# A change to a kernel

A Trainium2 kernel in Tile for eight cores. Each change is traced through the code before it is run; then its result is given, and at the end why.

## The reference

~~~python
import math
import jax, jax.numpy as jnp
from jax import lax
import numpy as np
D_MODEL = 1024
BATCH = 1
SEQ = 256
DEPTH = 2
CHUNK = 64
Q_BLOCK = 128
PLE_DIM = 256
MIX_WIDTH = D_MODEL // 2
POOL_WINDOWS = (2, 4, 8, 16)
POOL_GROUPS = len(POOL_WINDOWS)
POOL_GROUP_DIM = MIX_WIDTH // POOL_GROUPS
CONV_WIDTH = 3
ATTN_HEADS = 4
ATTN_HEAD_DIM = MIX_WIDTH // (2 * ATTN_HEADS)
ATTN_V_DIM = 2 * ATTN_HEAD_DIM
ATTN_QK_WIDTH = ATTN_HEADS * 2 * ATTN_HEAD_DIM
ATTN_V_WIDTH = ATTN_HEADS * ATTN_V_DIM
N_BRANCHES = 3
D_IN = 4 * MIX_WIDTH + 2 * ATTN_QK_WIDTH + ATTN_V_WIDTH + N_BRANCHES * D_MODEL
D_FF = 4 * D_MODEL
EPS = 1e-6
NEG_INF = -1e30
kernel_name = 'hybrid_pool_conv_diffattn_block'
def rms_norm(x, g):
    xf = x.astype(jnp.float32)
    y = xf * lax.rsqrt(jnp.mean(xf * xf, axis=-1, keepdims=True) + EPS)
    return (y * g.astype(jnp.float32)).astype(x.dtype)
def multiscale_pool(a, w, scale):
    b_, s_, _ = a.shape
    af = a.astype(jnp.float32).reshape(b_, s_, POOL_GROUPS, POOL_GROUP_DIM)
    cs = jnp.cumsum(af, axis=1)
    t = jnp.arange(s_)
    outs = []
    for g, win in enumerate(POOL_WINDOWS):
        csg = cs[:, :, g]
        prev = jnp.pad(csg, ((0, 0), (win, 0), (0, 0)))[:, :s_]
        cnt = jnp.minimum(t + 1, win).astype(jnp.float32)[None, :, None]
        outs.append((csg - prev) / cnt - af[:, :, g])
    pooled = jnp.stack(outs, axis=2)
    mixed = jnp.einsum('bsgc,gcd->bsgd', pooled, w.astype(jnp.float32))
    return (mixed.reshape(b_, s_, MIX_WIDTH) * scale.astype(jnp.float32)).astype(a.dtype)
def causal_depthwise_conv(z, w):
    c = z.shape[-1]
    return lax.conv_general_dilated(
        z, w[:, None, :].astype(z.dtype), window_strides=(1,),
        padding=[(CONV_WIDTH - 1, 0)], dimension_numbers=('NWC', 'WIO', 'NWC'),
        feature_group_count=c)
def diff_attention(q1, q2, k1, k2, v, lam):
    b_, s_, h_, d_ = q1.shape
    dv = v.shape[-1]
    nb = s_ // Q_BLOCK
    scale = d_ ** -0.5
    k1, k2, v = (t.transpose(0, 2, 1, 3) for t in (k1, k2, v))
    def to_blocks(q):
        return q.reshape(b_, nb, Q_BLOCK, h_, d_).transpose(1, 0, 3, 2, 4)
    key_chunk = jnp.arange(s_) // CHUNK
    def one_block(args):
        qb1, qb2, bi = args
        q_chunk = (bi * Q_BLOCK + jnp.arange(Q_BLOCK)) // CHUNK
        mask = key_chunk[None, :] <= q_chunk[:, None]
        def probs(q, k):
            s = jnp.einsum('bhqd,bhkd->bhqk', q, k).astype(jnp.float32) * scale
            return jax.nn.softmax(jnp.where(mask, s, NEG_INF), axis=-1)
        att = probs(qb1, k1) - lam * probs(qb2, k2)
        return jnp.einsum('bhqk,bhkd->bhqd', att.astype(v.dtype), v)
    out = lax.map(one_block, (to_blocks(q1), to_blocks(q2), jnp.arange(nb)))
    return out.transpose(1, 0, 3, 2, 4).reshape(b_, s_, h_, dv)
def setup_float32(seed: int = 0) -> dict:
    key = jax.random.key(0)
    ks = jax.random.split(key, 24)
    nrm = lambda k, shape, s: jax.random.normal(k, shape, jnp.float32) * s
    gain = lambda k, shape: 1.0 + 0.1 * jax.random.normal(k, shape, jnp.float32)
    L = DEPTH
    return {
        'x': nrm(ks[0], (BATCH, SEQ, D_MODEL), 1.0),
        'p': nrm(ks[1], (DEPTH, BATCH, SEQ, PLE_DIM), 1.0),
        'norm_mix_g': gain(ks[2], (L, D_MODEL)),
        'w_in': nrm(ks[3], (L, D_MODEL, D_IN), D_MODEL ** -0.5),
        'pool_w': nrm(ks[4], (L, POOL_GROUPS, POOL_GROUP_DIM, POOL_GROUP_DIM), POOL_GROUP_DIM ** -0.5),
        'pool_scale': gain(ks[5], (L, MIX_WIDTH)),
        'conv_w': nrm(ks[6], (L, CONV_WIDTH, MIX_WIDTH), CONV_WIDTH ** -0.5),
        'q_norm_g': gain(ks[7], (L, ATTN_HEAD_DIM)),
        'k_norm_g': gain(ks[8], (L, ATTN_HEAD_DIM)),
        'lam_q1': nrm(ks[9], (L, ATTN_HEAD_DIM), 0.1),
        'lam_k1': nrm(ks[10], (L, ATTN_HEAD_DIM), 0.1),
        'lam_q2': nrm(ks[11], (L, ATTN_HEAD_DIM), 0.1),
        'lam_k2': nrm(ks[12], (L, ATTN_HEAD_DIM), 0.1),
        'sub_norm_g': gain(ks[13], (L, ATTN_V_DIM)),
        'w_pool_out': nrm(ks[14], (L, MIX_WIDTH, D_MODEL), MIX_WIDTH ** -0.5),
        'w_conv_out': nrm(ks[15], (L, MIX_WIDTH, D_MODEL), MIX_WIDTH ** -0.5),
        'w_attn_out': nrm(ks[16], (L, ATTN_V_WIDTH, D_MODEL), ATTN_V_WIDTH ** -0.5),
        'w_o': nrm(ks[17], (L, D_MODEL, D_MODEL), D_MODEL ** -0.5),
        'norm_mlp_g': gain(ks[18], (L, D_MODEL)),
        'w_up': nrm(ks[19], (L, D_MODEL, D_FF), D_MODEL ** -0.5),
        'w_down': nrm(ks[20], (L, D_FF, D_MODEL), D_FF ** -0.5),
        'norm_ple_g': gain(ks[21], (L, D_MODEL)),
        'w_ple_gate': nrm(ks[22], (L, D_MODEL, D_MODEL), D_MODEL ** -0.5),
        'w_ple_proj': nrm(ks[23], (L, PLE_DIM, D_MODEL), PLE_DIM ** -0.5),
    }
def reference_float32(x, p, norm_mix_g, w_in, pool_w, pool_scale, conv_w, q_norm_g, k_norm_g,
              lam_q1, lam_k1, lam_q2, lam_k2, sub_norm_g, w_pool_out, w_conv_out,
              w_attn_out, w_o, norm_mlp_g, w_up, w_down, norm_ple_g, w_ple_gate, w_ple_proj):
    b_, s_, _ = x.shape
    sizes = [MIX_WIDTH, MIX_WIDTH, MIX_WIDTH, MIX_WIDTH,
             ATTN_QK_WIDTH, ATTN_QK_WIDTH, ATTN_V_WIDTH]
    split_at = [int(c) for c in np.cumsum(sizes)]
    h = x
    for i in range(DEPTH):
        u = rms_norm(h, norm_mix_g[i])
        proj = u @ w_in[i]
        a_in, c_x, c_b, c_c, q, k, v, gates = jnp.split(proj, split_at, axis=-1)
        y_a = multiscale_pool(a_in, pool_w[i], pool_scale[i])
        y_b = c_b * causal_depthwise_conv(c_c * c_x, conv_w[i])
        q = q.reshape(b_, s_, ATTN_HEADS, 2, ATTN_HEAD_DIM)
        k = k.reshape(b_, s_, ATTN_HEADS, 2, ATTN_HEAD_DIM)
        v = v.reshape(b_, s_, ATTN_HEADS, ATTN_V_DIM)
        q1 = rms_norm(q[..., 0, :], q_norm_g[i])
        q2 = rms_norm(q[..., 1, :], q_norm_g[i])
        k1 = rms_norm(k[..., 0, :], k_norm_g[i])
        k2 = rms_norm(k[..., 1, :], k_norm_g[i])
        lam_init = 0.8 - 0.6 * math.exp(-0.3 * i)
        lam = (jnp.exp(jnp.sum(lam_q1[i].astype(jnp.float32) * lam_k1[i].astype(jnp.float32)))
               - jnp.exp(jnp.sum(lam_q2[i].astype(jnp.float32) * lam_k2[i].astype(jnp.float32)))
               + lam_init)
        o = diff_attention(q1, q2, k1, k2, v, lam)
        o = rms_norm(o, sub_norm_g[i]) * (1.0 - lam_init)
        y_c = o.reshape(b_, s_, ATTN_V_WIDTH)
        g_a, g_b, g_c = jnp.split(jax.nn.sigmoid(gates), N_BRANCHES, axis=-1)
        merged = (g_a * (y_a @ w_pool_out[i])
                  + g_b * (y_b @ w_conv_out[i])
                  + g_c * (y_c @ w_attn_out[i]))
        h = h + merged @ w_o[i]
        m = rms_norm(h, norm_mlp_g[i])
        h = h + jnp.square(jax.nn.relu(m @ w_up[i])) @ w_down[i]
        e = rms_norm(h, norm_ple_g[i])
        h = h + jax.nn.sigmoid(e @ w_ple_gate[i]) * (p[i] @ w_ple_proj[i])
    return h
_drawn_inputs = setup_float32
def setup_float32(seed=0):
    import zlib
    import numpy as np
    out = dict(_drawn_inputs(seed))
    spreads = {}
    factors = {'lam_q1': 6.337, 'lam_q2': 4.043, 'norm_ple_g': 3.686}
    for name, (base, spread) in spreads.items():
        noise = np.random.default_rng([zlib.crc32(name.encode()), seed]).standard_normal(out[name].shape)
        drawn = base * np.exp(spread * noise) if base else spread * noise
        out[name] = __import__('jax').numpy.asarray(drawn.astype(out[name].dtype))
    for name, factor in factors.items():
        out[name] = (out[name] * factor).astype(out[name].dtype)
    return out
def setup_inputs():
    return {k: jnp.asarray(v).astype(jnp.bfloat16) for k, v in setup_float32(0).items()}
def reference(**inputs):
    out = reference_float32(**{k: v.astype(jnp.float32) for k, v in inputs.items()})
    return jax.tree.map(lambda v: v.astype(jnp.bfloat16), out)
~~~

## The kernel

This version passes the check below.

~~~python
import math
import ml_dtypes
import numpy as np
import concourse.bass as bass
from concourse import mybir
BF = mybir.dt.bfloat16
F32 = mybir.dt.float32
ACTF = mybir.ActivationFunctionType
OP = mybir.AluOpType
AX = mybir.AxisListType
ALL = ("core_a", "core_b", "hbm")
PAIRS = ("core_a", "core_b")
GROUPS = [list(range(8))]
EPS = 1e-6
WIN = (2, 4, 8, 16)
def input_shard_spec():
    return {
        "x": (None, None, ALL),
        "norm_mix_g": (None, ALL),
        "norm_mlp_g": (None, ALL),
        "norm_ple_g": (None, ALL),
        "conv_w": (None, None, PAIRS),
        "w_pool_out": (None, None, ALL),
        "w_conv_out": (None, None, ALL),
        "w_attn_out": (None, None, ALL),
        "w_o": (None, None, ALL),
        "w_up": (None, None, ALL),
        "w_down": (None, ALL, None),
        "w_ple_gate": (None, None, ALL),
        "w_ple_proj": (None, None, ALL),
    }
def _tables():
    bf = ml_dtypes.bfloat16
    shared = np.zeros((128, 128 + 128 + 256), np.float32)
    shared[:, 0:128] = np.eye(128)
    shared[0:64, 128:192] = 1.0 / 64
    shared[64:128, 192:256] = 1.0 / 64
    for c in range(4):
        for k in range(256):
            if k // 64 > c:
                shared[c, 256 + k] = -1e30
    per_core = np.zeros((8, 128, 384), np.float32)
    for pid in range(8):
        win, j = WIN[pid // 2], pid % 2
        m = np.zeros((256, 128), np.float32)
        for q in range(128):
            t = 128 * j + q
            cnt = min(t + 1, win)
            m[max(0, t - win + 1) : t + 1, q] = 1.0 / cnt
            m[t, q] -= 1.0
            per_core[pid, t // 64, 256 + q] = 1.0
        per_core[pid, :, 0:128] = m[0:128]
        per_core[pid, :, 128:256] = m[128:256]
    return shared.astype(bf), per_core.astype(bf)
def kernel(tc, ins, outs):
    nc = tc.nc
    pid = nc.partition_id()
    blk = pid // 2
    half = pid % 2
    shared_np, per_core_np = _tables()
    shared_d = nc.inline_tensor(shared_np, name="tab_shared")
    core_d = nc.inline_tensor(per_core_np, name="tab_core")
    with (
        tc.sbuf_pool(name="wts", bufs=1) as wp,
        tc.sbuf_pool(name="act", bufs=1) as ap,
        tc.psum_pool(name="ps", bufs=8) as pp,
    ):
        def ps(shape, dtype=F32):
            return pp.tile(shape, dtype, tag="ps", name="ps")
        def mm(out, pairs):
            n = len(pairs)
            for i, (a, b) in enumerate(pairs):
                nc.tensor.matmul(out, a, b, start=(i == 0), stop=(i == n - 1))
        def act(out, in_, f, **kw):
            return nc.scalar.activation(out, in_, f, **kw)
        V = nc.vector
        xs = wp.tile([128, 2, 128], BF, name="xs")
        nc.sync.dma_start(out=xs[:], in_=ins["x"][0].rearrange("(t p) c -> p t c", p=128))
        tabs = wp.tile([128, 512], BF, name="tabs")
        nc.scalar.dma_start(out=tabs[:], in_=shared_d[:, :])
        ident = tabs[:, 0:128]
        bd64 = tabs[:, 128:256]
        neg = tabs[:, 256:512]
        tabc = wp.tile([128, 384], BF, name="tabc")
        rows = wp.tile([34, 128], BF, name="rows")
        V.memset(rows[:], 0.0)
        R = {}
        at = 0
        def row_load(name, src, n, c0=0, width=128):
            nonlocal at
            nc.scalar.dma_start(out=rows[at : at + n, c0 : c0 + width], in_=src)
            R.setdefault(name, at)
            at += n
        row_load("mix", ins["norm_mix_g"][:, :], 2)
        row_load("mlp", ins["norm_mlp_g"][:, :], 2)
        row_load("ple", ins["norm_ple_g"][:, :], 2)
        row_load("qn", ins["q_norm_g"][:, :], 2, 0, 64)
        at -= 2
        row_load("qn", ins["q_norm_g"][:, :], 2, 64, 64)
        row_load("kn", ins["k_norm_g"][:, :], 2, 0, 64)
        at -= 2
        row_load("kn", ins["k_norm_g"][:, :], 2, 64, 64)
        row_load("pools", ins["pool_scale"].rearrange("l (g c) -> (l g) c", c=128), 8)
        row_load("conv", ins["conv_w"].rearrange("l k c -> (l k) c"), 6)
        row_load("sub", ins["sub_norm_g"][:, :], 2)
        row_load("lq1", ins["lam_q1"][:, :], 2, 0, 64)
        row_load("lq2", ins["lam_q2"][:, :], 2, 0, 64)
        row_load("lk1", ins["lam_k1"][:, :], 2, 0, 64)
        row_load("lk2", ins["lam_k2"][:, :], 2, 0, 64)
        W = [{} for _ in range(2)]
        C = dict(k=0, v=1, a=2, q=3, cx=4, cc=5, cb=6, g=7)
        base = dict(a=0, cx=512, cb=1024, cc=1536, q=2048, k=2560, v=3072)
        for l in range(2):
            w = W[l]
            w["in"] = wp.tile([128, 8, 1280], BF, name=f"w_in{l}")
            for nm in ("pool", "conv", "attn"):
                w[nm] = wp.tile([128, 4, 128], BF, name=f"w_{nm}{l}")
            w["pw"] = wp.tile([128, 4, 128], BF, name=f"pw{l}")
            w["o"] = wp.tile([128, 8, 128], BF, name=f"w_o{l}")
            w["up"] = wp.tile([128, 8, 512], BF, name=f"w_up{l}")
            w["down"] = wp.tile([128, 4, 1024], BF, name=f"w_down{l}")
            w["gate"] = wp.tile([128, 8, 128], BF, name=f"w_gate{l}")
            w["proj"] = wp.tile([128, 2, 128], BF, name=f"w_proj{l}")
            w["p"] = wp.tile([128, 2, 256], BF, name=f"p{l}")
        def load_layer(l):
            w = W[l]
            win = ins["w_in"][l].rearrange("(k p) c -> p k c", p=128)
            for nm in ("k", "v", "a", "q", "cx", "cc", "cb"):
                nc.sync.dma_start(
                    out=w["in"][:, :, C[nm] * 128 : C[nm] * 128 + 128],
                    in_=win[:, :, bass.ds(blk * 128 + base[nm], 128)],
                )
            for b in range(3):
                nc.sync.dma_start(
                    out=w["in"][:, :, 896 + b * 128 : 1024 + b * 128],
                    in_=win[:, :, bass.ds(pid * 128 + (3584 + b * 1024), 128)],
                )
            if l == 0:
                nc.sync.dma_start(out=tabc[:], in_=core_d[bass.ds(pid, 1)].rearrange("o p c -> p (o c)"))
            nc.sync.dma_start(out=w["pw"][:], in_=ins["pool_w"][l].rearrange("g c d -> c g d"))
            for nm in ("pool", "conv", "attn"):
                nc.sync.dma_start(out=w[nm][:], in_=ins[f"w_{nm}_out"][l].rearrange("(k p) c -> p k c", p=128))
            nc.sync.dma_start(out=w["o"][:], in_=ins["w_o"][l].rearrange("(k p) c -> p k c", p=128))
            nc.sync.dma_start(out=w["up"][:], in_=ins["w_up"][l].rearrange("(k p) c -> p k c", p=128))
            nc.sync.dma_start(out=w["down"][:], in_=ins["w_down"][l].rearrange("(k p) c -> p k c", p=128))
            nc.sync.dma_start(out=w["gate"][:], in_=ins["w_ple_gate"][l].rearrange("(k p) c -> p k c", p=128))
            nc.sync.dma_start(out=w["proj"][:], in_=ins["w_ple_proj"][l].rearrange("(k p) c -> p k c", p=128))
            nc.sync.dma_start(out=w["p"][:], in_=ins["p"][l, 0].rearrange("(t p) c -> p t c", p=128))
        load_layer(0)
        load_layer(1)
        ones = ap.tile([128, 128], BF, name="ones")
        V.memset(ones[:], 1.0)
        onesf = ap.tile([128, 128], F32, name="onesf")
        V.memset(onesf[:], 1.0)
        ones128 = ap.tile([128, 128], BF, name="ones128")
        V.memset(ones128[:], 1.0 / 128)
        epst = ap.tile([128, 1], F32, name="epst")
        V.memset(epst[:], EPS)
        HX = [ap.tile([128, 8, 258], BF, name=f"hx{l}") for l in range(2)]
        H1 = [ap.tile([128, 8, 256], BF, name=f"h1_{l}") for l in range(2)]
        H2 = [ap.tile([128, 8, 256], BF, name=f"h2_{l}") for l in range(2)]
        SQ = {n: ap.tile([128, 256], BF, name=f"sq_{n}") for n in ("x0", "x1", "h1_0", "h1_1", "h2_0", "h2_1")}
        YP = [ap.tile([128, 8, 2, 128], BF, name=f"yp{l}") for l in range(2)]
        YC = [ap.tile([128, 8, 128], BF, name=f"yc{l}") for l in range(2)]
        MG = [ap.tile([128, 8, 256], BF, name="mgall")] * 2
        RS = [ap.tile([128, 8, 256], BF, name=f"rs{l}") for l in range(2)]
        FIN = ap.tile([128, 2, 8, 128], BF, name="fin")
        for l in range(2):
            V.memset(HX[l][:, :, 0:2], 0.0)
        for t in SQ.values():
            V.memset(t[:], 0.0)
        shared = [t[:] for t in (*HX, *H1, *H2, *SQ.values(), *YP, *YC, MG[0], *RS, FIN)]
        with tc.collective(replica_groups=GROUPS, shared_outs=shared, sems=21) as cx:
            sem_it = iter(cx.sems)
            def gather(dst, src, pattern, kind="repeat"):
                s = next(sem_it)
                inc = cx.remote_dma_broadcast_einops(dst, src, remote_sem=s, **{kind: pattern})
                cx.wait_inc(s, inc, acquire=[dst])
            def send_ssq(name, h):
                sq = ap.tile([128, 256], BF, name="hsq")
                act(sq[:], h, ACTF.Square)
                sp = ps([128, 256])
                mm(sp[:], [(ones[:], sq[:])])
                row = ap.tile([1, 256], BF, name=f"ssq_row_{name}")
                act(row[:], sp[0:1, :], ACTF.Copy)
                gather(SQ[name][0:8, :], row[:], "R p f -> S (R p) f")
            def log_ms(name):
                sp = ps([128, 256])
                mm(sp[:], [(ones[:], SQ[name][:])])
                lg = ap.tile([128, 256], F32, name="lg")
                act(lg[:], sp[:], ACTF.Ln, scale=1.0 / 1024, bias=epst[:])
                return lg
            def rstd_col(name, scale=1.0):
                cp = ps([128, 2])
                for t in range(2):
                    mm(cp[:, t : t + 1], [(SQ[name][:, t * 128 : t * 128 + 128], ones[:, 0:1])])
                lc = ap.tile([128, 2], F32, name="lc")
                act(lc[:], cp[:], ACTF.Ln, scale=1.0 / 1024, bias=epst[:])
                rc = ap.tile([128, 2], F32, name=f"rc_{name}")
                act(rc[:], lc[:], ACTF.Exp, scale=-0.5)
                if scale != 1.0:
                    V.tensor_scalar(rc[:], rc[:], scale, None, OP.mult)
                return rc
            vp = ps([128, 34], BF)
            nc.tensor.transpose(vp[:], rows[:], ident[0:34, 0:34])
            vec = ap.tile([128, 34], F32, name="vec")
            V.tensor_copy(vec[:], vp[:])
            def col(name, i=0):
                return vec[:, R[name] + i : R[name] + i + 1]
            xp = ps([128, 256], BF)
            for t in range(2):
                nc.tensor.transpose(xp[:, t * 128 : t * 128 + 128], xs[:, t, :], ident)
            hg0 = ap.tile([128, 256], BF, name="hg0")
            V.tensor_scalar(hg0[:], xp[:], col("mix", 0), None, OP.mult)
            gather(HX[0][:, :, 2:258], hg0[:], "R p f -> S p R f")
            hres = ap.tile([128, 256], F32, name="hres_in")
            V.tensor_copy(hres[:], xp[:])
            send_ssq("x0", hres[:])
            prod = ap.tile([128, 4], F32, name="prod")
            V.tensor_tensor(prod[:], vec[:, R["lq1"] : R["lq1"] + 4], vec[:, R["lk1"] : R["lk1"] + 4], OP.mult)
            lp = ps([128, 4])
            mm(lp[:], [(onesf[:], prod[:])])
            lam_e = ap.tile([128, 4], F32, name="lam_e")
            act(lam_e[:], lp[:], ACTF.Exp)
            nlam = ap.tile([128, 2], F32, name="nlam")
            V.tensor_tensor(nlam[:], lam_e[:, 2:4], lam_e[:, 0:2], OP.subtract)
            gq = ap.tile([128, 2, 2], F32, name="gq")
            bd64f = ap.tile([128, 2], F32, name="bd64f")
            for s in range(2):
                V.tensor_copy(bd64f[:, s : s + 1], bd64[:, s * 64 : s * 64 + 1])
            for l in range(2):
                for s in range(2):
                    V.tensor_scalar(gq[:, l, s : s + 1], col("qn", l), bd64f[:, s : s + 1], 8.0, OP.mult, OP.mult)
            gs = ap.tile([128, 2], F32, name="gs")
            for l in range(2):
                li = 0.8 - 0.6 * math.exp(-0.3 * l)
                V.tensor_scalar(nlam[:, l : l + 1], nlam[:, l : l + 1], -li, None, OP.add)
                V.tensor_scalar(gs[:, l : l + 1], col("sub", l), 1.0 - li, None, OP.mult)
            def prep_layer(l):
                w = W[l]
                pt = ps([128, 4, 128], BF)
                for g in range(4):
                    nc.tensor.transpose(pt[:, g, :], w["pw"][:, g, :], ident)
                pwt = ap.tile([128, 4, 128], BF, name=f"pwt{l}")
                for g in range(4):
                    V.tensor_scalar(pwt[:, g, :], pt[:, g, :], col("pools", l * 4 + g), None, OP.mult)
                fp = ps([128, 4, 128])
                for g in range(4):
                    mm(fp[:, g, :], [(pwt[:, g, :], w["pool"][:, g, :])])
                w["F"] = ap.tile([128, 4, 128], BF, name=f"F{l}")
                V.tensor_copy(w["F"][:], fp[:])
                w["dg"] = ap.tile([128, 3, 128], BF, name=f"dg{l}")
                for k in range(3):
                    V.tensor_scalar(w["dg"][:, k, :], ident, col("conv", l * 3 + k), None, OP.mult)
            def prep_ple(l):
                w = W[l]
                tp = ps([128, 2, 256], BF)
                for k in range(2):
                    for t in range(2):
                        nc.tensor.transpose(tp[:, k, t * 128 : t * 128 + 128], w["p"][:, t, k * 128 : k * 128 + 128], ident)
                pT = ap.tile([128, 2, 256], BF, name=f"pT{l}")
                V.tensor_copy(pT[:], tp[:])
                qp = ps([128, 256])
                if l == 0:
                    mm(qp[:], [(w["proj"][:, k, :], pT[:, k, :]) for k in range(2)])
                else:
                    for t in range(2):
                        mm(qp[:, t * 128 : t * 128 + 128], [(pT[:, k, t * 128 : t * 128 + 128], w["proj"][:, k, :]) for k in range(2)])
                w["pp"] = ap.tile([128, 256], F32, name=f"pp{l}")
                act(w["pp"][:], qp[:], ACTF.Copy)
            for l in range(2):
                w = W[l]
                win = w["in"]
                hx = HX[l]
                def wcol(nm, k, n=128):
                    return win[:, k, C[nm] * 128 : C[nm] * 128 + n]
                hmy = ap.tile([128, 8, 130], BF, name="hmy")
                V.tensor_copy(hmy[:], hx[:, :, bass.ds(half * 128, 130)])
                kp = ps([128, 256])
                mm(kp[:], [(wcol("k", k), hx[:, k, 2:258]) for k in range(8)])
                qp = ps([128, 128])
                mm(qp[:], [(wcol("q", k), hmy[:, k, 2:130]) for k in range(8)])
                lg = log_ms(f"x{l}")
                rb = ap.tile([128, 258], F32, name="rb")
                V.memset(rb[:, 0:2], 0.0)
                act(rb[:, 2:258], lg[:], ACTF.Exp, scale=-0.5)
                rc = rstd_col(f"x{l}")
                rmy = ap.tile([128, 130], F32, name="rmy")
                V.tensor_copy(rmy[:], rb[:, bass.ds(half * 128, 130)])
                rmy2 = ap.tile([128, 130], F32, name="rmy2")
                V.tensor_tensor(rmy2[:], rmy[:], rmy[:], OP.mult)
                qk = ap.tile([128, 384], F32, name="qk")
                V.tensor_tensor(qk[:, 0:256], kp[:], rb[:, 2:258], OP.mult)
                V.tensor_tensor(qk[:, 256:384], qp[:], rmy[:, 2:130], OP.mult)
                sqk = ap.tile([128, 384], BF, name="sqk")
                act(sqk[:], qk[:], ACTF.Square)
                vap = [ps([128, 256]) for _ in range(2)]
                va = ap.tile([128, 2, 256], BF, name="va")
                for t in range(2):
                    mm(vap[t][:], [(hx[:, k, 2 + t * 128 : 130 + t * 128], wcol("v", k, 256)) for k in range(8)])
                nqk = ps([128, 384])
                mm(nqk[:], [(bd64, sqk[:])])
                lqk = ap.tile([128, 384], F32, name="lqk")
                act(lqk[:], nqk[:], ACTF.Ln, bias=epst[:])
                rqk = ap.tile([128, 384], F32, name="rqk")
                act(rqk[:], lqk[:], ACTF.Exp, scale=-0.5)
                for t in range(2):
                    act(va[:, t, :], vap[t][:], ACTF.Copy, scale=rc[:, t : t + 1])
                qkn = ap.tile([128, 512], BF, name="qkn")
                V.scalar_tensor_tensor(qkn[:, 0:256], qk[:, 0:256], col("kn", l), rqk[:, 0:256], OP.mult, OP.mult)
                for s in range(2):
                    V.scalar_tensor_tensor(qkn[:, 256 + s * 128 : 384 + s * 128], qk[:, 256:384], gq[:, l, s : s + 1], rqk[:, 256:384], OP.mult, OP.mult)
                sp = ps([128, 2, 256])
                for s in range(2):
                    mm(sp[:, s, :], [(tabc[:, 256:384], neg), (qkn[:, 256 + s * 128 : 384 + s * 128], qkn[:, 0:256])])
                nmx = ap.tile([128, 2], F32, name="nmx")
                V.tensor_reduce(nmx[:], sp[:], AX.X, OP.max, negate=True)
                pr = ap.tile([128, 2, 256], BF, name="pr")
                sums = ap.tile([128, 2], F32, name="sums")
                for s in range(2):
                    act(pr[:, s, :], sp[:, s, :], ACTF.Exp, bias=nmx[:, s : s + 1], accum_out=sums[:, s : s + 1])
                cxp = ps([128, 130])
                mm(cxp[:], [(wcol("cx", k), hmy[:, k, :]) for k in range(8)])
                ccp = ps([128, 130])
                mm(ccp[:], [(wcol("cc", k), hmy[:, k, :]) for k in range(8)])
                cbp = ps([128, 128])
                mm(cbp[:], [(wcol("cb", k), hmy[:, k, 2:130]) for k in range(8)])
                t1 = ap.tile([128, 130], F32, name="t1")
                V.tensor_tensor(t1[:], cxp[:], rmy2[:], OP.mult)
                z = ap.tile([128, 130], BF, name="z")
                V.tensor_tensor(z[:], ccp[:], t1[:], OP.mult)
                cb = ap.tile([128, 128], F32, name="cb")
                V.tensor_tensor(cb[:], cbp[:], rmy[:, 2:130], OP.mult)
                if l == 0:
                    prep_layer(0)
                cvp = ps([128, 128])
                mm(cvp[:], [(w["dg"][:, k, :], z[:, k : k + 128]) for k in range(3)])
                ypc = ap.tile([128, 2, 128], BF, name="ypc")
                V.tensor_tensor(ypc[:, 1, :], cvp[:], cb[:], OP.mult)
                plp = ps([128, 128])
                mm(plp[:], [(va[:, t, 128:256], tabc[:, t * 128 : t * 128 + 128]) for t in range(2)])
                act(ypc[:, 0, :], plp[:], ACTF.Copy)
                gather(YP[l][:], ypc[:], "R p b f -> S p R b f")
                rs = ap.tile([128, 2], F32, name="rs_")
                V.reciprocal(rs[:], sums[:])
                V.tensor_scalar(rs[:, 1:2], rs[:, 1:2], nlam[:, l : l + 1], None, OP.mult)
                p2 = ap.tile([128, 256], BF, name="p2")
                V.tensor_scalar(p2[:], pr[:, 1, :], rs[:, 1:2], None, OP.mult)
                att = ap.tile([128, 256], BF, name="att")
                V.scalar_tensor_tensor(att[:], pr[:, 0, :], rs[:, 0:1], p2[:], OP.mult, OP.add)
                tp = ps([128, 2, 128], BF)
                for t in range(2):
                    nc.tensor.transpose(tp[:, t, :], att[:, t * 128 : t * 128 + 128], ident)
                attT = ap.tile([128, 2, 128], BF, name="attT")
                V.tensor_copy(attT[:], tp[:])
                op_ = ps([128, 128])
                mm(op_[:], [(va[:, t, 0:128], attT[:, t, :]) for t in range(2)])
                sqo = ap.tile([128, 128], BF, name="sqo")
                act(sqo[:], op_[:], ACTF.Square)
                nop_ = ps([128, 128])
                mm(nop_[:], [(ones128[:], sqo[:])])
                lo = ap.tile([128, 128], F32, name="lo")
                act(lo[:], nop_[:], ACTF.Ln, bias=epst[:])
                ro = ap.tile([128, 128], F32, name="ro")
                act(ro[:], lo[:], ACTF.Exp, scale=-0.5)
                yc = ap.tile([128, 128], BF, name="yc")
                V.scalar_tensor_tensor(yc[:], op_[:], gs[:, l : l + 1], ro[:], OP.mult, OP.mult)
                gather(YC[l][:], yc[:], "R p f -> S p R f")
                gt = ap.tile([128, 3, 256], F32, name="gt")
                for b in range(3):
                    gp = ps([128, 256])
                    mm(gp[:], [(win[:, k, 896 + b * 128 : 1024 + b * 128], hx[:, k, 2:258]) for k in range(8)])
                    V.tensor_tensor(gt[:, b, :], gp[:], rb[:, 2:258], OP.mult)
                act(gt[:], gt[:], ACTF.Exp, scale=-1.0)
                V.tensor_scalar(gt[:], gt[:], 1.0, None, OP.add)
                V.reciprocal(gt[:], gt[:])
                prep_ple(l)
                def yv(t, b, i):
                    if b is None:
                        return t[:, 2 * i : 2 * i + 2, :]
                    return t[:, 2 * i : 2 * i + 2, b, :]
                m0 = ps([128, 256])
                mm(m0[:], [(w["F"][:, i, :], yv(YP[l], 0, i)) for i in range(4)])
                m1 = ps([128, 256])
                mm(m1[:], [(w["conv"][:, i, :], yv(YP[l], 1, i)) for i in range(4)])
                ma = ap.tile([128, 256], F32, name="ma")
                V.tensor_tensor(ma[:], m0[:], gt[:, 0, :], OP.mult)
                mb = ap.tile([128, 256], F32, name="mb")
                V.tensor_tensor(mb[:], m1[:], gt[:, 1, :], OP.mult)
                V.tensor_tensor(ma[:], ma[:], mb[:], OP.add)
                m2 = ps([128, 256])
                mm(m2[:], [(w["attn"][:, i, :], yv(YC[l], None, i)) for i in range(4)])
                mc = ap.tile([128, 256], F32, name="mc")
                V.tensor_tensor(mc[:], m2[:], gt[:, 2, :], OP.mult)
                mg = ap.tile([128, 256], BF, name="mg")
                V.tensor_tensor(mg[:], mc[:], ma[:], OP.add)
                gather(MG[l][:], mg[:], "R p f -> S p R f")
                hgm = ap.tile([128, 256], F32, name="hgm")
                V.tensor_scalar(hgm[:], hres[:], col("mlp", l), None, OP.mult)
                op1 = ps([128, 256])
                mm(op1[:], [(w["o"][:, k, :], MG[l][:, k, :]) for k in range(8)])
                hg1 = ap.tile([128, 256], BF, name="hg1")
                V.scalar_tensor_tensor(hg1[:], op1[:], col("mlp", l), hgm[:], OP.mult, OP.add)
                gather(H1[l][:], hg1[:], "R p f -> S p R f")
                h1 = ap.tile([128, 256], F32, name=f"h1r{l}")
                V.tensor_tensor(h1[:], op1[:], hres[:], OP.add)
                send_ssq(f"h1_{l}", h1[:])
                hid = ap.tile([128, 4, 256], BF, name="hid")
                for m in range(4):
                    up = ps([128, 256])
                    mm(up[:], [(w["up"][:, k, m * 128 : m * 128 + 128], H1[l][:, k, :]) for k in range(8)])
                    rl = ap.tile([128, 256], BF, name="rl", bufs=2)
                    act(rl[:], up[:], ACTF.Relu)
                    V.tensor_tensor(hid[:, m, :], rl[:], rl[:], OP.mult)
                lg1 = log_ms(f"h1_{l}")
                r2 = ap.tile([128, 256], F32, name="r2")
                act(r2[:], lg1[:], ACTF.Exp, scale=-1.0)
                dn = ap.tile([128, 8, 256], BF, name="dn")
                for m in range(8):
                    dp = ps([128, 256])
                    mm(dp[:], [(w["down"][:, k, m * 128 : m * 128 + 128], hid[:, k, :]) for k in range(4)])
                    if m % 2:
                        V.tensor_copy(dn[:, m, :], dp[:])
                    else:
                        act(dn[:, m, :], dp[:], ACTF.Copy)
                gather(RS[l][:], dn[:], "R p S f -> S p R f", kind="rearrange")
                if l == 0:
                    prep_layer(1)
                rp = ps([128, 256])
                mm(rp[:], [(ident, RS[l][:, r, :]) for r in range(8)])
                h2 = ap.tile([128, 256], F32, name=f"h2r{l}")
                V.tensor_tensor(h2[:], rp[:], r2[:], OP.mult)
                V.tensor_tensor(h2[:], h2[:], h1[:], OP.add)
                hg2 = ap.tile([128, 256], BF, name="hg2")
                V.tensor_scalar(hg2[:], h2[:], col("ple", l), None, OP.mult)
                gather(H2[l][:], hg2[:], "R p f -> S p R f")
                send_ssq(f"h2_{l}", h2[:])
                if l == 0:
                    gp = ps([128, 256])
                    mm(gp[:], [(w["gate"][:, k, :], H2[l][:, k, :]) for k in range(8)])
                    lg2 = log_ms(f"h2_{l}")
                    r3 = ap.tile([128, 256], F32, name="r3")
                    act(r3[:], lg2[:], ACTF.Exp, scale=-0.5)
                    e = ap.tile([128, 256], F32, name="e")
                    V.tensor_tensor(e[:], gp[:], r3[:], OP.mult)
                    act(e[:], e[:], ACTF.Exp, scale=-1.0)
                    V.tensor_scalar(e[:], e[:], 1.0, None, OP.add)
                    V.reciprocal(e[:], e[:])
                    V.tensor_tensor(e[:], e[:], w["pp"][:], OP.mult)
                    h3 = ap.tile([128, 256], F32, name="h3")
                    V.tensor_tensor(h3[:], e[:], h2[:], OP.add)
                    hg3 = ap.tile([128, 256], BF, name="hg3")
                    V.tensor_scalar(hg3[:], h3[:], col("mix", 1), None, OP.mult)
                    gather(HX[1][:, :, 2:258], hg3[:], "R p f -> S p R f")
                    send_ssq("x1", h3[:])
                    hres = h3
                else:
                    identf = ap.tile([128, 128], F32, name="identf")
                    V.tensor_copy(identf[:], ident)
                    h2t = ps([128, 256])
                    for t in range(2):
                        nc.tensor.transpose(h2t[:, t * 128 : t * 128 + 128], h2[:, t * 128 : t * 128 + 128], identf[:])
                    nrc = rstd_col(f"h2_{l}", -1.0)
                    gp = ps([128, 256])
                    e = ap.tile([128, 256], F32, name="e")
                    fin = ap.tile([128, 2, 128], BF, name="fin_mine")
                    for t in range(2):
                        sl = slice(t * 128, t * 128 + 128)
                        mm(gp[:, sl], [(H2[l][:, k, sl], w["gate"][:, k, :]) for k in range(8)])
                    for t in range(2):
                        sl = slice(t * 128, t * 128 + 128)
                        act(e[:, sl], gp[:, sl], ACTF.Exp, scale=nrc[:, t : t + 1])
                    V.tensor_scalar(e[:], e[:], 1.0, None, OP.add)
                    V.reciprocal(e[:], e[:])
                    V.tensor_tensor(e[:], e[:], w["pp"][:], OP.mult)
                    V.tensor_tensor(fin[:], e[:], h2t[:], OP.add)
                    gather(FIN[:], fin[:], "R p t c -> S p t R c")
            nc.sync.dma_start(
                out=outs[0][0].rearrange("(t p) c -> p t c", p=128),
                in_=FIN[:].rearrange("p t r c -> p t (r c)"),
            )
~~~

## The check

Each version is built for the chip and then run in the instruction-level simulator with its race detector on. The run must end, and the outputs must be finite and agree with the reference within bounds. A version can fail by a data race, a semaphore race, a deadlock, NaN or inf, wrong values, a read of memory that it has not written, or a refusal by the build. The simulator fills memory that was never written with NaN and refuses most reads of bytes that still belong to an earlier tile. Tile gives a tile its slot at its first write; tiles of one tag take their slots in the order in which the code first writes them, while other ready work may be reordered; a deadlock over slots is found when the kernel is built.

## Change 1, to the kernel above

~~~diff
--- before.py
+++ after.py
@@ -70,10 +70,34 @@
         def mm(out, pairs):
             n = len(pairs)
             for i, (a, b) in enumerate(pairs):
-                nc.tensor.matmul(out, a, b, start=(i == 0), stop=(i == n - 1))
+                r = nc.tensor.matmul(out, a, b, start=(i == 0), stop=(i == n - 1))
+                if i == 0:
+                    first = r
+            return first
         def act(out, in_, f, **kw):
             return nc.scalar.activation(out, in_, f, **kw)
         V = nc.vector
+        nc.scalar.preload_act_table_set("natural_log_exp_and_others")
+        def after(i, j):
+            tc.add_manual_dep(
+                i.ins,
+                j.ins.name,
+                mybir.DependencyInfo(mybir.DependencyClass.Sync, mybir.DependencyReason.DATA),
+                reason="pace the weight loads",
+            )
+        loads = []
+        def load(out, in_, gate=None):
+            d = nc.sync.dma_start(out=out, in_=in_)
+            if gate is not None:
+                after(d, gate)
+            if len(loads) >= 2:
+                after(d, loads[-2])
+            loads.append(d)
+        def sigmoid_from(t):
+            act(t, t, ACTF.Exp, scale=-1.0)
+            V.tensor_scalar(t, t, 1e18, None, OP.min)
+            act(t, t, ACTF.Ln, bias=1.0)
+            act(t, t, ACTF.Exp, scale=-1.0)
         xs = wp.tile([128, 2, 128], BF, name="xs")
         nc.sync.dma_start(out=xs[:], in_=ins["x"][0].rearrange("(t p) c -> p t c", p=128))
         tabs = wp.tile([128, 512], BF, name="tabs")
@@ -122,32 +146,40 @@
             w["gate"] = wp.tile([128, 8, 128], BF, name=f"w_gate{l}")
             w["proj"] = wp.tile([128, 2, 128], BF, name=f"w_proj{l}")
             w["p"] = wp.tile([128, 2, 256], BF, name=f"p{l}")
-        def load_layer(l):
+        def load_in(l, names, gate=None):
             w = W[l]
             win = ins["w_in"][l].rearrange("(k p) c -> p k c", p=128)
-            for nm in ("k", "v", "a", "q", "cx", "cc", "cb"):
-                nc.sync.dma_start(
-                    out=w["in"][:, :, C[nm] * 128 : C[nm] * 128 + 128],
-                    in_=win[:, :, bass.ds(blk * 128 + base[nm], 128)],
-                )
-            for b in range(3):
-                nc.sync.dma_start(
-                    out=w["in"][:, :, 896 + b * 128 : 1024 + b * 128],
-                    in_=win[:, :, bass.ds(pid * 128 + (3584 + b * 1024), 128)],
-                )
-            if l == 0:
-                nc.sync.dma_start(out=tabc[:], in_=core_d[bass.ds(pid, 1)].rearrange("o p c -> p (o c)"))
-            nc.sync.dma_start(out=w["pw"][:], in_=ins["pool_w"][l].rearrange("g c d -> c g d"))
+            for nm in names:
+                if nm[0] == "g":
+                    b = int(nm[1])
+                    load(w["in"][:, :, 896 + b * 128 : 1024 + b * 128], win[:, :, bass.ds(pid * 128 + (3584 + b * 1024), 128)], gate)
+                else:
+                    load(w["in"][:, :, C[nm] * 128 : C[nm] * 128 + 128], win[:, :, bass.ds(blk * 128 + base[nm], 128)], gate)
+        def load_out(l, gate=None):
+            w = W[l]
+            load(w["pw"][:], ins["pool_w"][l].rearrange("g c d -> c g d"), gate)
             for nm in ("pool", "conv", "attn"):
-                nc.sync.dma_start(out=w[nm][:], in_=ins[f"w_{nm}_out"][l].rearrange("(k p) c -> p k c", p=128))
-            nc.sync.dma_start(out=w["o"][:], in_=ins["w_o"][l].rearrange("(k p) c -> p k c", p=128))
-            nc.sync.dma_start(out=w["up"][:], in_=ins["w_up"][l].rearrange("(k p) c -> p k c", p=128))
-            nc.sync.dma_start(out=w["down"][:], in_=ins["w_down"][l].rearrange("(k p) c -> p k c", p=128))
-            nc.sync.dma_start(out=w["gate"][:], in_=ins["w_ple_gate"][l].rearrange("(k p) c -> p k c", p=128))
-            nc.sync.dma_start(out=w["proj"][:], in_=ins["w_ple_proj"][l].rearrange("(k p) c -> p k c", p=128))
-            nc.sync.dma_start(out=w["p"][:], in_=ins["p"][l, 0].rearrange("(t p) c -> p t c", p=128))
-        load_layer(0)
-        load_layer(1)
+                load(w[nm][:], ins[f"w_{nm}_out"][l].rearrange("(k p) c -> p k c", p=128), gate)
+        def load_o(l, gate=None):
+            load(W[l]["o"][:], ins["w_o"][l].rearrange("(k p) c -> p k c", p=128), gate)
+        def load_up(l, gate=None, parts=range(4)):
+            for q in parts:
+                load(W[l]["up"][:, 2 * q : 2 * q + 2, :], ins["w_up"][l].rearrange("(k p) c -> p k c", p=128)[:, 2 * q : 2 * q + 2, :], gate)
+        def load_down(l, gate=None):
+            for q in range(4):
+                load(W[l]["down"][:, q, :], ins["w_down"][l, q * 128 : q * 128 + 128, :], gate)
+        def load_ple(l, gate=None):
+            w = W[l]
+            load(w["gate"][:], ins["w_ple_gate"][l].rearrange("(k p) c -> p k c", p=128), gate)
+            load(w["proj"][:], ins["w_ple_proj"][l].rearrange("(k p) c -> p k c", p=128), gate)
+            load(w["p"][:], ins["p"][l, 0].rearrange("(t p) c -> p t c", p=128), gate)
+        nc.scalar.dma_start(out=tabc[:], in_=core_d[bass.ds(pid, 1)].rearrange("o p c -> p (o c)"))
+        load_in(0, ("k", "q", "v", "a", "cx", "cc", "cb", "g0", "g1", "g2"))
+        load_out(0)
+        load_o(0)
+        load_up(0)
+        load_down(0)
+        load_ple(0)
         ones = ap.tile([128, 128], BF, name="ones")
         V.memset(ones[:], 1.0)
         onesf = ap.tile([128, 128], F32, name="onesf")
@@ -249,9 +281,6 @@
                     mm(fp[:, g, :], [(pwt[:, g, :], w["pool"][:, g, :])])
                 w["F"] = ap.tile([128, 4, 128], BF, name=f"F{l}")
                 V.tensor_copy(w["F"][:], fp[:])
-                w["dg"] = ap.tile([128, 3, 128], BF, name=f"dg{l}")
-                for k in range(3):
-                    V.tensor_scalar(w["dg"][:, k, :], ident, col("conv", l * 3 + k), None, OP.mult)
             def prep_ple(l):
                 w = W[l]
                 tp = ps([128, 2, 256], BF)
@@ -272,12 +301,18 @@
                 w = W[l]
                 win = w["in"]
                 hx = HX[l]
+                w["dg"] = ap.tile([128, 3, 128], BF, name=f"dg{l}")
                 def wcol(nm, k, n=128):
                     return win[:, k, C[nm] * 128 : C[nm] * 128 + n]
                 hmy = ap.tile([128, 8, 130], BF, name="hmy")
                 V.tensor_copy(hmy[:], hx[:, :, bass.ds(half * 128, 130)])
                 kp = ps([128, 256])
-                mm(kp[:], [(wcol("k", k), hx[:, k, 2:258]) for k in range(8)])
+                first = mm(kp[:], [(wcol("k", k), hx[:, k, 2:258]) for k in range(8)])
+                if l == 1:
+                    load_in(1, ("cb", "g0", "g1", "g2"), first)
+                    load_out(1, first)
+                    load_o(1, first)
+                    load_up(1, first, (0, 1))
                 qp = ps([128, 128])
                 mm(qp[:], [(wcol("q", k), hmy[:, k, 2:130]) for k in range(8)])
                 lg = log_ms(f"x{l}")
@@ -331,8 +366,8 @@
                 V.tensor_tensor(z[:], ccp[:], t1[:], OP.mult)
                 cb = ap.tile([128, 128], F32, name="cb")
                 V.tensor_tensor(cb[:], cbp[:], rmy[:, 2:130], OP.mult)
-                if l == 0:
-                    prep_layer(0)
+                for k in range(3):
+                    V.tensor_scalar(w["dg"][:, k, :], ident, col("conv", l * 3 + k), None, OP.mult)
                 cvp = ps([128, 128])
                 mm(cvp[:], [(w["dg"][:, k, :], z[:, k : k + 128]) for k in range(3)])
                 ypc = ap.tile([128, 2, 128], BF, name="ypc")
@@ -366,14 +401,14 @@
                 yc = ap.tile([128, 128], BF, name="yc")
                 V.scalar_tensor_tensor(yc[:], op_[:], gs[:, l : l + 1], ro[:], OP.mult, OP.mult)
                 gather(YC[l][:], yc[:], "R p f -> S p R f")
+                if l == 0:
+                    prep_layer(0)
                 gt = ap.tile([128, 3, 256], F32, name="gt")
                 for b in range(3):
                     gp = ps([128, 256])
                     mm(gp[:], [(win[:, k, 896 + b * 128 : 1024 + b * 128], hx[:, k, 2:258]) for k in range(8)])
                     V.tensor_tensor(gt[:, b, :], gp[:], rb[:, 2:258], OP.mult)
-                act(gt[:], gt[:], ACTF.Exp, scale=-1.0)
-                V.tensor_scalar(gt[:], gt[:], 1.0, None, OP.add)
-                V.reciprocal(gt[:], gt[:])
+                sigmoid_from(gt[:])
                 prep_ple(l)
                 def yv(t, b, i):
                     if b is None:
@@ -408,7 +443,13 @@
                 hid = ap.tile([128, 4, 256], BF, name="hid")
                 for m in range(4):
                     up = ps([128, 256])
-                    mm(up[:], [(w["up"][:, k, m * 128 : m * 128 + 128], H1[l][:, k, :]) for k in range(8)])
+                    first = mm(up[:], [(w["up"][:, k, m * 128 : m * 128 + 128], H1[l][:, k, :]) for k in range(8)])
+                    if m == 0 and l == 0:
+                        load_in(1, ("k", "q", "v", "a"), first)
+                    if m == 0 and l == 1:
+                        load_up(1, first, (2, 3))
+                        load_down(1, first)
+                        load_ple(1, first)
                     rl = ap.tile([128, 256], BF, name="rl", bufs=2)
                     act(rl[:], up[:], ACTF.Relu)
                     V.tensor_tensor(hid[:, m, :], rl[:], rl[:], OP.mult)
@@ -437,15 +478,14 @@
                 send_ssq(f"h2_{l}", h2[:])
                 if l == 0:
                     gp = ps([128, 256])
-                    mm(gp[:], [(w["gate"][:, k, :], H2[l][:, k, :]) for k in range(8)])
+                    first = mm(gp[:], [(w["gate"][:, k, :], H2[l][:, k, :]) for k in range(8)])
+                    load_in(1, ("cx", "cc"), first)
                     lg2 = log_ms(f"h2_{l}")
                     r3 = ap.tile([128, 256], F32, name="r3")
                     act(r3[:], lg2[:], ACTF.Exp, scale=-0.5)
                     e = ap.tile([128, 256], F32, name="e")
                     V.tensor_tensor(e[:], gp[:], r3[:], OP.mult)
-                    act(e[:], e[:], ACTF.Exp, scale=-1.0)
-                    V.tensor_scalar(e[:], e[:], 1.0, None, OP.add)
-                    V.reciprocal(e[:], e[:])
+                    sigmoid_from(e[:])
                     V.tensor_tensor(e[:], e[:], w["pp"][:], OP.mult)
                     h3 = ap.tile([128, 256], F32, name="h3")
                     V.tensor_tensor(h3[:], e[:], h2[:], OP.add)
@@ -470,8 +510,9 @@
                     for t in range(2):
                         sl = slice(t * 128, t * 128 + 128)
                         act(e[:, sl], gp[:, sl], ACTF.Exp, scale=nrc[:, t : t + 1])
-                    V.tensor_scalar(e[:], e[:], 1.0, None, OP.add)
-                    V.reciprocal(e[:], e[:])
+                    V.tensor_scalar(e[:], e[:], 1e18, None, OP.min)
+                    act(e[:], e[:], ACTF.Ln, bias=1.0)
+                    act(e[:], e[:], ACTF.Exp, scale=-1.0)
                     V.tensor_tensor(e[:], e[:], w["pp"][:], OP.mult)
                     V.tensor_tensor(fin[:], e[:], h2t[:], OP.add)
                     gather(FIN[:], fin[:], "R p t c -> S p t R c")
~~~

### Trace

1. Hunks, in order.
 - `mm` now returns its first matmul. A preload of one activation table set is added, with the helpers `after`, `load` and `sigmoid_from`. `load` ties each sync DMA to the load two places earlier and, optionally, to a matmul.
 - `load_layer` becomes `load_in`, `load_out`, `load_o`, `load_up`, `load_down` and `load_ple`. The two calls become one full set for layer 0. `tabc` moves to the scalar queue.
 - `prep_layer` loses the `dg` tile and its three writes.
 - The layer loop creates `dg`. At l == 1 the key matmul gates loads of `cb`, `g0..g2`, the `load_out` set, `o`, and half of `up`.
 - `dg` is filled before `cvp`, and `prep_layer(0)` moves from there to after the YC gather.
 - The gate sigmoid becomes Exp, min, Ln, Exp.
 - The `up` loop gates `load_in(1, k q v a)` at l == 0, and `load_up(1, first, (2, 3))`, `load_down(1)`, `load_ple(1)` at l == 1.
 - The layer-0 PLE gate matmul gates `load_in(1, cx cc)`, and its sigmoid changes.
 - The last sigmoid changes in the same manner.

2. Layer 0 loads. Are all of its weights written before use? `load_in(0, ...)` names all ten column blocks: seven of 128 columns at `C[nm] * 128` (0 to 895), and three gates at 896, 1024 and 1152, ending at 1280. `load_out(0)` fills `pw`, `pool`, `conv` and `attn`. `load_up(0)` runs q = 0..3 over k pairs 0-1, 2-3, 4-5 and 6-7. `load_down(0)` writes `[:, q, :]` for q = 0..3 from rows q*128 onward, the same layout as `(k p) c -> p k c`. `load_ple(0)` fills three tiles. All precede layer 0's code, so layer 0 is covered.

3. Pacing. Can the manual edges form a cycle within layer 0? Load n is tied to load n-2, which is earlier in the same list, and no layer-0 load has a gate. These edges all point to earlier instructions, so there is no loop among them.

4. `tabc` on the scalar queue: one [128, 384] write, first read by `sp` (`tabc[:, 256:384]`) and `plp`. The write is issued before both in program order and Tile orders a read on it. Fine.

5. `dg`. It is now a tile per layer, written by `V.tensor_scalar(w["dg"][:, k, :], ident, ...)` for k = 0, 1, 2 just above the `cvp` matmul that reads k = 0..2. All 3*128 columns are written. `prep_layer(0)` now sits after the YC gather and before `m0`, which reads `w["F"]`; the order holds for layer 0.

6. Who writes layer 1's tiles, and when? The old `load_layer(1)` wrote all of W[1] before any compute. The new writers, in program order, are:
 - l = 0, `up` loop, m = 0: `in` columns k, q, v, a.
 - l = 0, after the PLE gate matmul: `in` columns cx, cc.
 - l = 1, after `kp`: cb, g0-g2, then `pw`, `pool`, `conv`, `attn`, `o`, and `up` parts 0, 1.
 - l = 1, `up` loop, m = 0: `up` parts 2, 3, then `down`, then `gate`, `proj`, `p`.
 Each must be matched against its first read.

7. `prep_layer(1)`. The diff moves only `prep_layer(0)`. The lines `if l == 0:` / `prep_layer(1)` after the RS gather lie in no hunk, so they still run in the l == 0 trip. There `nc.tensor.transpose(pt[:, g, :], w["pw"][:, g, :], ident)` with w = W[1] reads `pw1` for g = 0..3. `load_out(1, first)` stands under `if l == 1:`, in the next trip. At that point in the trace `pw1` has no writer at all. The next lines read `w["pool"]` of layer 1 for `fp`, also unwritten. Could the later DMA be ordered ahead of the read? Tile takes dependencies from the order in which accesses are written. A write after a read is held behind that read; it does not feed it. The DMA is moreover gated on the layer-1 `kp`, whose HX[1] comes from a later gather. So the transposes read bytes that nobody has written.

8. The same question for `prep_ple(1)`. It is called after `sigmoid_from(gt[:])` in the l == 1 trip and transposes `w["p"][:, t, ...]`, then multiplies by `w["proj"]`. `load_ple(1, first)` comes later, in the `up` loop after the MG and H1 gathers. A second read before any write.

9. The `up` loop at l == 1, m = 0. `mm` emits all eight matmuls before it returns `first`: k = 0..3 read parts 0 and 1, already loaded; k = 4..7 read `w["up"][:, 4..7, 0:128]`. `load_up(1, first, (2, 3))` follows the call. The gate names matmul k = 0, yet the reads at k = 4..7 precede the write in program order. A third such read. For m = 1..3 the parts have been written by then.

10. Remaining layer-1 reads. `kp` and `qp` read columns k and q, written in the l = 0 `up` loop; `vap` reads v and a; `cxp` and `ccp` read cx and cc, written after the layer-0 gate matmul. `cbp` and the gates come after the loads placed behind `kp`. `conv`, `attn` and `o` are loaded before `m1`, `m2` and `op1`. `down` and `gate` are loaded before `dp` and the final gate matmul. These are in order.

11. Arithmetic of the sigmoids: e^-x, clipped at 1e18, then ln(1 + t), then exp(-ln(1 + t)), which equals 1/(1 + t). The accumulator-free activations of `sigmoid_from` run on SBUF fp32 tiles; the clip keeps the Ln argument finite even if Exp saturates. Ln and Exp share the `natural_log_exp_and_others` set, as the Trainium skill's ScalarE LUT page states. How `bias=1.0` is lowered is not printed.

12. Weighing. Three reads before writing exist, at fixed program positions, so no schedule cures them. Earliest is the PE transpose of `pw1` in the layer-0 trip. Its consequence would be NaN in `F1` if the read were let through, but the root is the read of never-written memory, met first either when a slotless tile is read at build time or at the simulated read. The forecast is failure by such a read, at `prep_layer(1)`.

Verdict before the run: it reads memory that it has not written, or goes out of bounds (chance of passing: 2 in 100).

### Result

The version produced NaN or inf.

~~~text
concourse.bass_interp.WorkerFailure: Worker process crashed during simulation: 1 (exit code 1), 2 (exit code 1), 3 (exit code 1), 4 (exit code 1), 5 (exit code 1), 6 (exit code 1), 7 (exit code 1), 8 (exit code 1)
Worker 1 raised bass_rust.NonfiniteError: ps_648 has 16384 nan elements, 100%
(The other workers' errors are in this exception's `raised`, and on stderr.)
~~~

## Trying a fix

Step 7 found it: worker 1's 16384 NaN elements in `ps_648` are 128 x 128, likely one slab `pt[:, g, :]` transposed from unwritten `pw1`. Prepare layer 1 after `load_out(1, first)`. Steps 8 and 9 name the same slip for `p1`, `w_proj1` and `w_up1`; these loads move earlier.

~~~diff
--- before.py
+++ after.py
@@ -313,5 +313,6 @@
                     load_out(1, first)
                     load_o(1, first)
-                    load_up(1, first, (0, 1))
+                    load_up(1, first)
+                    load_ple(1, first)
                 qp = ps([128, 128])
                 mm(qp[:], [(wcol("q", k), hmy[:, k, 2:130]) for k in range(8)])
@@ -402,6 +403,5 @@
                 V.scalar_tensor_tensor(yc[:], op_[:], gs[:, l : l + 1], ro[:], OP.mult, OP.mult)
                 gather(YC[l][:], yc[:], "R p f -> S p R f")
-                if l == 0:
-                    prep_layer(0)
+                prep_layer(l)
                 gt = ap.tile([128, 3, 256], F32, name="gt")
                 for b in range(3):
@@ -448,7 +448,5 @@
                         load_in(1, ("k", "q", "v", "a"), first)
                     if m == 0 and l == 1:
-                        load_up(1, first, (2, 3))
                         load_down(1, first)
-                        load_ple(1, first)
                     rl = ap.tile([128, 256], BF, name="rl", bufs=2)
                     act(rl[:], up[:], ACTF.Relu)
@@ -466,6 +464,4 @@
                         act(dn[:, m, :], dp[:], ACTF.Copy)
                 gather(RS[l][:], dn[:], "R p S f -> S p R f", kind="rearrange")
-                if l == 0:
-                    prep_layer(1)
                 rp = ps([128, 256])
                 mm(rp[:], [(ident, RS[l][:, r, :]) for r in range(8)])
~~~

Every layer-1 weight is now written in program order before its first read, and all gates still name earlier matmuls. Both trips prepare `F` at the place where layer 0 already does, so the PSUM tile order has a printed precedent. No tile is added. The remaining risk is slot order among the moved layer-1 tiles, or a numeric fault in the new sigmoids that the NaN hid; both look small. Chance of passing: 90 in 100.

The patched version passed the check.

By the code, the reads at three places stood ahead of their loads. The run shows that the patch as a whole, which moves `prep_layer(1)` behind its loads and moves the loads of `up`, `p` and `proj` ahead of their reads, removes the fault; no run tested one hunk alone, and the patched version was not run on a chip. The patch cures the fault. It gives up preparing layer 1's `F` in the layer-0 trip and gating `up` parts 2, 3 and the PLE loads on the `up` loop. Another place to mend is `prep_ple(l)`, which could follow the `up` loop, since `pp` is read later.

## Why change 1 failed

Tile takes a dependency from the order in which accesses are written, so a load written after a read waits for that read and cannot feed it. The read of `pw1` therefore met the NaN with which the simulator fills unwritten memory. The original kernel was protected by `load_layer(1)`, ahead of every read of layer 1's weights.

On a chip this is harm (not run): `w["F"]` of layer 1 would be built from leftover SBUF bytes and used in `m0`, giving wrong outputs.

The trace in hindsight. The forecast was right about the cause; step 7 decided it. It was wrong about how the failure is reported. Step 12, "met first either when a slotless tile is read at build time or at the simulated read": the build finished and the read was let through; a NaN check on a PSUM tile stopped the run. Step 12's "NaN in `F1`" holds as a consequence, but the check stopped the run earlier, at a `ps` tile, likely `pt`. Step 12, "Three reads before writing exist": there are three places, but five tiles are read there before their loads (`pw`, `pool`, `p`, `proj` and `up`).

The later faults of steps 8 and 9 hold by the code but were not reached. The patched version has neither: `load_ple(1, first)` and all four parts of `load_up(1, first)` stand behind `kp`, ahead of `prep_ple(l)` and the `up` loop. It keeps the `bias=1.0` lines of step 11, so their lowering is not a fault that this check finds.

To carry over. When the load of a tile is moved later in the code, list every read of each moved tile, including preparation calls for the next layer in untouched lines, and check that its load stands earlier in program order.
